# Two transformer layers: neighbourhood, latent and sliding-window attention, modulated norms, gated feed-forward

A Trainium2 kernel in Tile, and a series of changes to it. Each change is traced through the code, then its result is given.

The kernel keeps activations transposed, eight [128, 768] tiles of 512 latent and 256 context tokens, and runs two layers with modulated norms, attention and a gated feed-forward network. Projections split float32 operands into a rounded part and a remainder and add three matmul products in PSUM; ScalarE and VectorE evacuate the banks, GpSimd takes part of the elementwise work, and the sync queue issues most DMAs. `attend` interleaves the score front of one job with the weighted-sum back of the job before it, and calls `step` to advance projections and finishing work queued in `side_work`. All SBUF tiles come from one pool whose tags have fixed slot counts (`BUFS`), PSUM banks from tags "s", "t", "o" and "d". Tile derives the semaphores from the data dependencies; a tile waits for a slot of its tag in the order in which the code first writes that tag's tiles.

## The inputs

The reference program's inputs, by name, type and shape:

~~~text
x: float32 [1, 512, 1024]
c: float32 [1, 1024]
ctx: float32 [1, 256, 1024]
c_ctx: float32 [1024]
mod_w: float32 [2, 1024, 6144]
mod_b: float32 [2, 6144]
even_w_in: float32 [1, 1024, 1952]
mla_q_norm: float32 [1, 256]
mla_kv_norm: float32 [1, 128]
mla_w_q_up: float32 [1, 256, 768]
mla_w_uk: float32 [1, 8, 128, 64]
mla_w_uv: float32 [1, 8, 128, 64]
na_rel_bias: float32 [1, 8, 15, 31]
even_w_out: float32 [1, 1024, 1024]
odd_w_in: float32 [1, 1024, 1280]
swa_sinks: float32 [1, 16]
odd_w_out: float32 [1, 1024, 1024]
ffn_w_gate_up: float32 [2, 1024, 5632]
ffn_w_down: float32 [2, 2816, 1024]
final_norm: float32 [1024]
~~~

## The kernel

This version passes the check below.

~~~python
from collections import deque
from contextlib import ExitStack, contextmanager
import numpy as np
import concourse.bass as bass
from concourse import mybir
from concourse._compat import with_exitstack
F32 = mybir.dt.float32
F32R = mybir.dt.float32r
AF = mybir.ActivationFunctionType
ALU = mybir.AluOpType
AX = mybir.AxisListType
P = 128
D = 1024
KT = D // P
NL = 512
NX = 256
NT = NL + NX
GW = 64
CB = 16
NBLK = 4
EPS = 1e-6
BIG = -1e30
NFF = 22
CHUNKS = ((0, 6), (6, 6), (12, 5), (17, 5))
MLA_SCALE = 96.0 ** -0.5
LOWEST = -3.0e38
LATS = slice(0, NL)
CTXS = slice(NL, NT)
BUFS = dict(b=24, part=4, st=12, wr=3, wh=3, wl=3, p=8, ph=4, pl=4, sm=10, nb=2)
SIZES = dict(b=3072, st=3072, p=3072, nb=3072, wr=4096, wh=4096, wl=4096, ph=2048, pl=2048, sm=96)
PBUFS = dict(s=3, t=2, o=1, d=2)
LAG = 1
EV = "ldr"
WHEN = 1
QF, Q1, SW0 = 1, 1, 10
NR = "nb"
LATER = 300
PE_MODS = ((0, 1), (0, 4))
SCALES = (1, 1, 1, 1, 0, 0, 0, 0)
KEEP = 1
OUTQ = 1
E0, E1, EF = 1, 1, 0
ORDER = ("q", "q01", "q2k", "nm")
COPY = ("vva", "vva", "vva")
L3 = 50
SCHED = dict(auto_bufs=True)
TURN = ("t", "ttd", "ttd")
LOWER = 50
HB = 0
HF = 0
LOE = {(0, 2, 0): None, (0, 2, 1): 1, (0, 5, 0): None, (0, 5, 1): 1, (1, 2, 0): None, (1, 2, 1): None, (1, 5, 0): None, (1, 5, 1): None}
PATTERN = ("fbsfbsfbsfs",) * 3
BG = ((1, 2, 1, 1, 0), 4, (2, 0), (0, 0))
STEPS = ((6, 10, 8, 10), 3, 4)
HALVES = (slice(0, 256), slice(256, 512))
SWAP8 = [(i // 16) * 16 + (i % 16 + 8) % 16 for i in range(32)]
SWAP16 = [(i + 16) % 32 for i in range(32)]
def span(n):
    return max(0, n - 1), min(NBLK, n + 2)
@with_exitstack
def hybrid_kernel(ctx: ExitStack, tc, I, out):
    nc = tc.nc
    sb = ctx.enter_context(tc.tile_pool(name="sb", bufs=1))
    ps = ctx.enter_context(tc.tile_pool(name="ps", bufs=1, space=bass.MemoryType.PSUM))
    dr = ctx.enter_context(tc.tile_pool(name="dr", bufs=1, space=bass.MemoryType.DRAM))
    count = [0]
    def T(tag, shape, dt=F32):
        count[0] += 1
        if tag not in SIZES:
            return sb.tile(shape, dt, tag=tag, name=f"{tag}_{count[0]}", bufs=BUFS.get(tag, 1))
        n = int(np.prod(shape[1:]))
        t = sb.tile([P, SIZES[tag] // (2 if dt == mybir.dt.bfloat16 else 4)], dt, tag=tag, name=f"{tag}_{count[0]}",
                    bufs=BUFS[tag])[: shape[0], :n]
        if len(shape) == 3:
            t = t.rearrange("p (a b) -> p a b", a=shape[1])
        return t
    def B(dt=F32, tag="b"):
        return T(tag, [P, NT], dt)
    def PS(tag):
        count[0] += 1
        return ps.tile([P, 512], F32, tag=tag, name=f"ps{tag}_{count[0]}", bufs=PBUFS[tag])
    ring = [0]
    def PG():
        ring[0] += 1
        return PS("stsdtsd"[ring[0] % 7])
    def dma(o, i):
        return nc.sync.dma_start(f(o), f(i))
    V, S, G, PE = nc.vector, nc.scalar, nc.gpsimd, nc.tensor
    def f(ap):
        return ap.bitcast(F32) if ap.dtype == F32R else ap
    def const(name, shape, dt=F32):
        t = T(name if dt is F32 else "nb", shape, F32)
        dma(t, I[name])
        if dt is F32:
            return t
        r = T(name + "_r", shape, dt)
        S.copy(r, t)
        return r
    cond_col, pick = T("cond_col", [P, KT, 32]), T("pick", [P, 2])
    dma(cond_col, I["cond_col"])
    dma(pick, I["pick"])
    cond = T("cond", [P, 2, D])
    X = [B() for _ in range(KT)]
    for k in range(KT):
        dma(X[k][:, LATS], I["xc"][k, :, LATS])
    modb = const("modb", [P, 96])
    ident_r = const("ident", [P, P], F32R)
    def load_cond():
        for v in range(2):
            dma(cond[:, v, :], I["cond"][v].partition_broadcast(P))
            S.activation(cond[:, v, :], cond[:, v, :], AF.Silu)
    ident = f(ident_r)
    eps = T("eps", [P, 1])
    V.memset(eps, EPS)
    ones = T("ones", [P, P])
    V.memset(ones, 1.0)
    zeros = T("zeros", [P, 1])
    G.memset(zeros, 0.0)
    S.activation(cond_col, cond_col, AF.Silu)
    MOD = {}
    dense = [True]
    def mods_pe(l, comp, get):
        one = float(comp in (1, 4))
        for v in range(2):
            MOD[l, comp, v] = T(f"mod{l}{comp}{v}", [P, 8])
        for c in range(4):
            o = get()
            for k in range(KT):
                if k % 2 == 0:
                    w = T("st", [P, 512]) if comp == 1 else T(("ph", "pl")[k // 2 % 2], [P, 512])
                    dma(w, I["mod_wp"][PE_MODS.index((l, comp)), c, k // 2])
                g = slice(32 * (k % 4), 32 * (k % 4) + 32)
                PE.matmul(o[g, :NX], cond_col[:, k], w[:, NX * (k % 2) : NX * (k % 2) + NX], start=k < 4, stop=k > 3)
            t, d = T("p", [P, NX]), get()
            S.copy(t, o[:, :NX])
            for m in range(2):
                PE.matmul(d[:, 2 * m : 2 * m + 2], t[:, m * P : (m + 1) * P], pick, start=True, stop=True)
            for v in range(2):
                r = MOD[l, comp, v][:, 2 * c : 2 * c + 2]
                at = l * 48 + comp * 8 + 2 * c
                V.scalar_tensor_tensor(r, d[:, :4].rearrange("p (m x) -> p m x", x=2)[:, :, v], one,
                                       modb[:, at : at + 2], op0=ALU.add, op1=ALU.add)
                for m in range(2):
                    MOD[l, comp, v, 2 * c + m] = r[:, m : m + 1]
            yield
    def mod_tile(l, comp, m, vecs):
        at, ts, one = l * 48 + comp * 8 + m, {}, float(comp in (1, 4))
        for v in vecs:
            if m == 0:
                MOD[l, comp, v] = T(f"mod{l}{comp}{v}", [P, 8])
            ts[v] = MOD[l, comp, v][:, m : m + 1]
        if dense[0]:
            rs, ws = [], []
            for i in range(2):
                w, c = T(("ph", "pl")[i], [P, 512]), slice(512 * i, 512 * i + 512)
                dma(w, I["mod_w"][at, :, c])
                if 0 in vecs:
                    junk = T("p", [P, 512], mybir.dt.bfloat16)
                    V.tensor_tensor_reduce(out=junk, in0=w, in1=cond[:, 0, c], op0=ALU.mult, op1=ALU.add, scale=1.0,
                                           scalar=ts[0] if i else 0.0, accum_out=ts[0])
                ws.append(w)
            if 0 in vecs:
                V.scalar_tensor_tensor(ts[0], ts[0], one, modb[:, at : at + 1], op0=ALU.add, op1=ALU.add)
                MOD[l, comp, 0, m] = ts[0]
                yield
            if 1 in vecs:
                for i, w in enumerate(ws):
                    rs.append(T("part", [P, 1]))
                    G.tensor_tensor(w, w, cond[:, 1, 512 * i : 512 * i + 512], op=ALU.mult)
                    S.activation(w, w, AF.Identity, accum_out=rs[i])
                V.tensor_tensor(ts[1], rs[0], rs[1], op=ALU.add)
                V.scalar_tensor_tensor(ts[1], ts[1], one, modb[:, at : at + 1], op0=ALU.add, op1=ALU.add)
                MOD[l, comp, 1, m] = ts[1]
                yield
            return
        w = T("wr", [P, D])
        dma(w, I["mod_w"][at])
        for v, t in ts.items():
            junk = T("pl", [P, D], mybir.dt.bfloat16)
            V.tensor_tensor_reduce(out=junk, in0=w, in1=cond[:, v, :], op0=ALU.mult, op1=ALU.add, scale=1.0, scalar=0.0,
                                   accum_out=t)
            V.scalar_tensor_tensor(t, t, one, modb[:, at : at + 1], op0=ALU.add, op1=ALU.add)
            MOD[l, comp, v, m] = t
            yield
    def component(l, comp):
        if (l, comp) in PE_MODS:
            yield from mods_pe(l, comp, PG if dense[0] else PQ)
            return
        for m in range(KT):
            yield from mod_tile(l, comp, m, (0, 1))
    def all_mods():
        for comp in (2, 4, 3, 5):
            yield from component(0, comp)
        for comp in (1, 0):
            yield from component(1, comp)
        for comp in (2, 4, 3, 5):
            for m in range(KT):
                yield from mod_tile(1, comp, m, (0,))
    mods = all_mods()
    def bg(n=1):
        for _ in range(n):
            next(mods, None)
    def mod(*which):
        while which not in MOD:
            bg()
        return MOD[which]
    def load_w(src, kt, m, eng=None, tag=None):
        r = T("wr", [P, kt * m])
        dma(r, src)
        h, lo = (B(F32R, tag)[:, : kt * m] if tag else T(x, [P, kt * m], F32R) for x in ("wh", "wl"))
        S.copy(h, r)
        (G if eng else V).tensor_tensor(lo, r, f(h), op=ALU.subtract)
        return tuple(x.rearrange("p (k m) -> p k m", k=kt) for x in (h, lo))
    def mm3(outs, w, mov, first=True, last=True):
        wh, wl = w
        n = len(mov)
        for o, c in outs:
            for k, (mh, ml) in enumerate(mov):
                PE.matmul(o, wh[:, k], mh[:, c], start=first and k == 0, stop=False)
                PE.matmul(o, wh[:, k], ml[:, c], start=False, stop=False)
                PE.matmul(o, wl[:, k], mh[:, c], start=False, stop=last and k == n - 1)
    def banks(cols, get, rows=P):
        return [(get()[:rows, : c.stop - c.start], c) for c in cols]
    def PQ():
        return PS("d")
    outs = [0, None]
    def PO():
        if PBUFS["o"] > 1:
            return PS("o")[:, :NX]
        outs[0] += 1
        return outs[1][:, HALVES[outs[0] % 2]]
    def split(src, eng=None, dst=None):
        p, n = src.shape
        h, lo = dst or (B(F32R), B(F32R))
        S.copy(h[:p, :n], src)
        (eng or V).tensor_tensor(lo[:p, :n], src, f(h[:p, :n]), op=ALU.subtract)
        return h, lo
    def square_sum(acc, src, c, tag="p", eng=None):
        n = c.stop - c.start
        t = B(tag=tag)
        S.activation(t[:, :n], src[:, c], AF.Square)
        if acc is None:
            return t
        (eng or V).tensor_tensor(acc[:, :n], acc[:, :n], t[:, :n], op=ALU.add)
        return acc
    def rstd(acc, nfeat, c, r, get=PQ, tag="p"):
        n = c.stop - c.start
        m, d = n // P, get()
        col, diag = T("sm", [P, 6, 2]), B(tag=tag)
        col = col.rearrange("p a b -> p (a b)")[:, :m]
        for i in range(m):
            PE.matmul(d[:, i : i + 1], acc[:, i * P : (i + 1) * P], ones[:, :1], start=True, stop=True)
        S.activation(col, d[:, :m], AF.Sqrt, bias=eps, scale=1.0 / nfeat)
        V.reciprocal(col, col)
        V.tensor_tensor(diag[:, :n].rearrange("p (a b) -> p a b", b=P), ident.unsqueeze(1).to_broadcast([P, m, P]),
                        col.unsqueeze(2).to_broadcast([P, m, P]), op=ALU.mult)
        for i in range(0, n, 512):
            w = min(512, n - i)
            d = get()
            PE.matmul(d[:, :w], ones, diag[:, i : i + w], start=True, stop=True)
            S.copy(r[:, c.start + i : c.start + i + w], d[:, :w])
    def rms(srcs, c, r, get=PQ, tag="p"):
        acc = None
        for s in srcs:
            acc = square_sum(acc, s, c, tag)
        rstd(acc, P * len(srcs), c, r, get, tag)
    def modulate(dst, src, k, r, l, comp, v, c, eng=None):
        t = B(tag="p")
        h, lo = dst
        sc, sh = mod(l, comp + 1, v, k), mod(l, comp, v, k)
        V.scalar_tensor_tensor(t[:, c], src[:, c], sc, r[:, c], op0=ALU.mult, op1=ALU.mult)
        S.activation(h[:, c], t[:, c], AF.Identity, bias=sh, scale=1.0)
        V.scalar_tensor_tensor(lo[:, c], t[:, c], sh, f(h[:, c]), op0=ALU.add, op1=ALU.subtract)
    class Norm:
        def __init__(self, src, use, eng=None):
            self.src, self.use, self.eng, self.acc, self.r = src, use, eng, None, None
        def add(self, k, c):
            self.acc = square_sum(self.acc if k else None, self.src[k], c, eng=self.eng)
        def rest(self, acc, c, v):
            self.r = self.r or B(tag=NR)
            rstd(acc, D, c, self.r, PG)
            yield
            for k in range(KT):
                self.use(k, self.r, c, v)
                yield
    def modulated(src, l, comp, eng=None):
        res = []
        def use(k, r, c, v):
            if k == len(res):
                res.append((B(F32R), B(F32R)))
            modulate(res[k], src[k], k, r, l, comp, v, c, eng)
        return Norm(src, use, eng), res
    def rope(dst, src, tabs, swap, scale=1.0, tag="b", eng=None):
        p = src.shape[0]
        x, y = B(tag=tag), B(tag=tag)
        S.activation(x[:p, LATS], src, AF.Copy, scale=scale)
        V.stream_shuffle(y[:p, LATS], x[:p, LATS], mask=swap)
        eng = eng or G
        eng.tensor_tensor(x[:p, LATS], x[:p, LATS], tabs[:p, 0, :], op=ALU.mult)
        eng.tensor_tensor(y[:p, LATS], y[:p, LATS], tabs[:p, 1, :], op=ALU.mult)
        eng.tensor_tensor(dst, x[:p, LATS], y[:p, LATS], op=ALU.add)
    def finish_pair(po, dn, nq):
        rc, hl = T("sm", [P, 6, 2]), T("sm", [P, 6, 4], F32R)
        h, lo = (hl.rearrange("p q (s x) -> p q s x", x=2)[:, :nq, :, x] for x in range(2))
        V.reciprocal(rc[:, :nq], dn[:, :nq])
        V.tensor_copy(h, rc[:, :nq])
        V.tensor_tensor(lo, rc[:, :nq], f(h), op=ALU.subtract)
        for q0, n in ((0, 4), (4, 2))[: 1 if nq == 4 else 2]:
            c = slice(q0 * P, (q0 + n) * P)
            d = PS("t")
            for i in range(n):
                PE.matmul(d[:4, i * P : (i + 1) * P], hl[:, q0 + i, :], ident_r, start=True, stop=True)
            rows = T("pl", [P, 512], F32R)
            S.copy(rows[:4, : n * P], d[:4, : n * P])
            d = PS("t")
            PE.matmul(d[:, : n * P], sel, rows[:4, : n * P], start=True, stop=True)
            V.tensor_tensor(po[:, c], po[:, c], d[:, : n * P], op=ALU.mult)
    turns, phase = [0], [0]
    def copy(dst, src):
        turns[1:] = [turns[1] + 1] if turns[1:] else [1]
        if COPY[phase[0]][turns[1] % len(COPY[phase[0]])] == "v":
            V.tensor_copy(dst, src)
        else:
            S.copy(dst, src)
    def turned(blocks):
        n = len(blocks) * P
        turns[0] += 1
        o = PS(TURN[phase[0]][turns[0] % len(TURN[phase[0]])])
        for i, b in enumerate(blocks):
            PE.transpose(o[:, i * P : (i + 1) * P], b, ident)
        t = T(("ph", "pl")[turns[0] % 2], [P, 512])
        copy(t[:, :n], o[:, :n])
        return t
    def units_of(blocks, qtiles):
        units, cur = [], []
        for kt in sorted({kt for _, kt in blocks}, key=lambda kt: (kt < 4, kt)):
            qs = [q for q in qtiles if (q, kt) in blocks]
            if len(cur) + len(qs) > 4:
                units.append(cur)
                cur = []
            cur += [(kt, q) for q in qs]
        return units + [cur]
    def weighted(o, lanes):
        us = [units_of(blocks, qs) for _, blocks, qs in lanes]
        for n in range(len(us[0])):
            parts = [turned([blocks[q, kt] for kt, q in us[i][n]]) for i, (_, blocks, _) in enumerate(lanes)]
            at = 0
            while at < len(us[0][n]):
                for i, (v, _, qs) in enumerate(lanes):
                    kt, q = us[i][n][at]
                    w = sum(1 for x in us[i][n] if x[0] == kt)
                    r = slice(64 * i, 64 * i + 64)
                    c = slice((q - qs[0]) * P, (q - qs[0] + w) * P)
                    first, last = (n, at) == (0, 0), n == len(us[i]) - 1 and at + w == len(us[i][n])
                    PE.matmul(o[r, c], v(kt), parts[i][:, at * P : (at + w) * P], start=first, stop=last)
                at += w
            yield
    def exps(p, c, nm, dn):
        S.activation(p[:, c], p[:, c], AF.Exp, bias=nm, scale=-1.0, accum_out=dn)
    def take(p, c, s, bias, start, nm):
        V.tensor_tensor_reduce(out=p[:, c], in0=s, in1=bias, op0=ALU.add, op1=ALU.min, scale=-1.0, scalar=start,
                               accum_out=nm)
    class Head:
        def __init__(self, side, scores, v, reach, bias, start, sums, mins):
            self.side, self.scores, self.v, self.reach, self.bias, self.start = side, scores, v, reach, bias, start
            self.dn = lambda q: sums[:, q, side : side + 1]
            self.mx = lambda q: mins[:, q, side : side + 1]
    def latent_lane(h, qs, blocks):
        sc = PS("s")
        for i, n in enumerate(qs):
            h.scores(sc[:, i * NX : (i + 1) * NX], n, CTXS)
        for i, n in enumerate(qs):
            a, z = h.reach(n)
            w = (z - a) * P
            s = PS("s")[:, :w]
            h.scores(s, n, slice(a * P, z * P))
            p = B(tag="p")
            take(p, slice(w, w + NX), sc[:, i * NX : (i + 1) * NX], zeros.to_broadcast([P, NX]), h.start, h.mx(n))
            take(p, slice(0, w), s, h.bias(n), h.mx(n), h.mx(n))
            exps(p, slice(0, w + NX), h.mx(n), h.dn(n))
            for j, kt in enumerate([*range(a, z), 4, 5]):
                blocks[n, kt] = p[:, j * P : (j + 1) * P]
            yield True
    def context_lane(h, qs, blocks):
        sc, p = PS("s"), B(tag="p")
        for i, n in enumerate(qs):
            c = slice(i * NX, (i + 1) * NX)
            h.scores(sc[:, c], n, CTXS)
            take(p, c, sc[:, c], zeros.to_broadcast([P, NX]), -LOWEST, h.mx(n))
            exps(p, c, h.mx(n), h.dn(n))
            for j in range(2):
                blocks[n, 4 + j] = p[:, i * NX + j * P : i * NX + (j + 1) * P]
        yield True
    def job(lanes, use, then=None):
        all_blocks = [{} for _ in lanes]
        for (h, qs), blocks in zip(lanes, all_blocks):
            yield from (latent_lane if qs[0] < 4 else context_lane)(h, qs, blocks)
        yield False
        o = PO()
        yield from weighted(o, [(h.v, blocks, qs) for (h, qs), blocks in zip(lanes, all_blocks)])
        use(o)
        if then:
            beside(then)
    def pair_jobs(hs, po, ctx_q, then):
        for qs in (((4, 5),) if ctx_q else ()) + ((0, 1), (2, 3)):
            c = slice(qs[0] * P, qs[0] * P + NX)
            yield job([(h, qs) for h in hs], lambda o, c=c: S.copy(po[:, c], o), then if qs[0] == 2 else None)
    def head_jobs(h, po, then):
        r = slice(64 * h.side, 64 * h.side + 64)
        for qs in ((4,), (5,)), ((0, 1), (2, 3)):
            def use(o, qs=qs):
                for i, x in enumerate(qs):
                    c = slice(x[0] * P, (x[-1] + 1) * P)
                    S.copy(po[r, c], o[64 * i : 64 * i + 64, : c.stop - c.start])
            yield job([(h, x) for x in qs], use, then if qs[0][0] == 0 else None)
    @contextmanager
    def shifted(by):
        tc.cur_priority += by
        yield
        tc.cur_priority -= by
    side_work, lower = deque(), [LOWER]
    def step(n=1):
        for _ in range(n):
            while side_work:
                try:
                    with shifted(lower[0]):
                        next(side_work[0])
                    break
                except StopIteration:
                    side_work.popleft()
    def drain(gen=None):
        while side_work and (gen is None or gen in side_work):
            step()
    rate, len_jobs = [(0, 0)], [1]
    def attend(jobs, lag=LAG):
        todo = deque()
        outs[1] = PS("o") if PBUFS["o"] == 1 else None
        for j in jobs:
            n, units = rate[0]
            bg(int(len_jobs[0] * units) - int((len_jobs[0] - 1) * units))
            len_jobs[0] += 1
            pattern = PATTERN[phase[0]]
            sides, back, front = pattern.count("s"), todo.popleft() if len(todo) >= lag else None, True
            i = 0
            for x in pattern:
                if x == "s":
                    step((i + 1) * n // sides - i * n // sides)
                    i += 1
                elif x == "f":
                    front = front and next(j)
                elif back:
                    back = None if next(back, back) is back else back
            while front:
                front = next(j)
            if back:
                for _ in back:
                    pass
            todo.append(j)
        for j in todo:
            for _ in j:
                pass
    def new_q():
        return [T("st", [P, NT], F32R) for _ in range(2)]
    def new_k():
        return [(T("st", [P, NT], F32R), T("st", [P, NT], F32R)) for _ in range(2)]
    def put_q(ts, scale):
        def use(src, c):
            for side, t in enumerate(ts):
                r, x = slice(64 * side, 64 * side + 64), slice(64 - 64 * side, 128 - 64 * side)
                if scale is None:
                    S.copy(t[r, c], src[r])
                    G.tensor_tensor(t[x, c], src[r], f(t[r, c]), op=ALU.subtract)
                    continue
                S.activation(t[r, c], src[r], AF.Copy, scale=scale)
                V.scalar_tensor_tensor(t[x, c], src[r], scale, f(t[r, c]), op0=ALU.mult, op1=ALU.subtract)
        return use
    def put_k(ks):
        def use(src, c):
            for side, (k1, k2) in enumerate(ks):
                r, x = slice(64 * side, 64 * side + 64), slice(64 - 64 * side, 128 - 64 * side)
                S.copy(k1[r, c], src[r])
                S.copy(k1[x, c], src[r])
                V.tensor_tensor(k2[r, c], src[r], f(k1[r, c]), op=ALU.subtract)
                V.tensor_tensor(k2[x, c], src[r], f(k1[r, c]), op=ALU.subtract)
        return use
    def put(t, rows=P, scale=1.0):
        def use(src, c):
            S.activation(t[:rows, c], src, AF.Copy, scale=scale)
        return use
    def stacked_scores(t1, ks):
        def scores(o, q, keys):
            x = t1[:, q * P : (q + 1) * P]
            PE.matmul(o, x, ks[0][:, keys], start=True, stop=False)
            PE.matmul(o, x, ks[1][:, keys], start=False, stop=True)
        return scores
    r = B(tag="nb")
    rms(X, LATS, r, lambda: PS("t"))
    A = [(B(F32R), B(F32R)) for _ in range(KT)]
    def load_start(k):
        w = T("wr", [P, 768])
        dma(w, I["w_start"][k])
        return split(w, dst=(T("wh", [P, 768], F32R), T("wl", [P, 768], F32R)))
    def three(o, a, b, first, last):
        PE.matmul(o, a[0], b[0], start=first, stop=False)
        PE.matmul(o, a[0], b[1], start=False, stop=False)
        PE.matmul(o, a[1], b[0], start=False, stop=last)
    def start_products(k, c, ov, oqk):
        w = load_start(k)
        wv = [x[:, :512] for x in w]
        for i, o in enumerate(ov):
            tok = slice(c.start + i * P, c.start + (i + 1) * P)
            three(o, [x[:, tok] for x in A[k]], wv, k == 0, k == KT - 1)
        for i, o in enumerate(oqk):
            three(o, [x[:, 512 + i * P : 640 + i * P] for x in w], [x[:, c] for x in A[k]], k == 0, k == KT - 1)
    def project(src, use, cols=(LATS, CTXS), m=P, every=2, eng=None, w=None, get=PQ):
        w = w or load_w(src, KT, m, eng)
        for c in cols:
            o, _ = banks([c], get, m)[0]
            for k in range(KT):
                mm3([(o, c)], (w[0][:, k : k + 1], w[1][:, k : k + 1]), A[k : k + 1], k == 0, k == KT - 1)
                if k % every == every - 1:
                    yield
            use(o, c)
    def put_vs(vs, kt, o):
        for p in range(4):
            copy(vs[p][:, kt * P : (kt + 1) * P], o[:, p * P : (p + 1) * P])
    def keys_of(v, side):
        return lambda kt: v[:, kt * P + 64 * side : kt * P + 64 * side + 64]
    ov = [PS("s"), PS("s"), PS("s"), PS("t")]
    oqk = [PS("d"), PS("d")]
    turn = [0]
    def PM():
        turn[0] += 1
        return PS("ot"[turn[0] % 2])
    scales = mods_pe(0, 1, PM)
    for k in range(KT):
        for _ in range(SCALES[k]):
            next(scales)
        if k == 0:
            load_cond()
        shift = mod_tile(0, 0, k, (0, 1))
        next(shift)
        modulate(A[k], X[k], k, r, 0, 0, 0, LATS)
        if WHEN == 0:
            next(shift)
        if WHEN == 3 and k:
            next(last)
        last = shift
        start_products(k, LATS, ov, oqk)
        if WHEN == 1:
            next(shift)
    if WHEN == 3:
        next(last)
    sel = const("sel", [4, P], F32R)
    VN = [B() for _ in range(4)]
    sets = [(new_q(), new_k()) for _ in range(2)]
    put_q(sets[0][0], 0.125)(oqk[0], LATS)
    put_k(sets[0][1])(oqk[1], LATS)
    for t in range(4):
        put_vs(VN, t, ov[t])
    first = [project(I["w_in0"][1], put_q(sets[1][0], 0.125)), project(I["w_in0"][5], put_k(sets[1][1]))]
    for g in first:
        for _ in range(4):
            next(g)
    tc.cur_priority += LATER
    for k in range(KT):
        dma(X[k][:, CTXS], I["xc"][k, :, CTXS])
    rms(X, CTXS, r, lambda: PS("t"))
    for k in range(KT):
        modulate(A[k], X[k], k, r, 0, 0, 1, CTXS)
    tc.cur_priority -= LATER
    ov = [PS("s"), PS("s")]
    oqk = [PS("s")[:, :NX], PS("t")[:, :NX]]
    for k in range(KT):
        start_products(k, CTXS, ov, oqk)
    put_q(sets[0][0], 0.125)(oqk[0], CTXS)
    put_k(sets[0][1])(oqk[1], CTXS)
    for t in range(2):
        put_vs(VN, 4 + t, ov[t])
    def beside(gen):
        side_work.append(gen)
        return gen
    def nb_tiles(h):
        ts = [T("nb", [P, 640]) for _ in range(2)]
        for i in range(2):
            dma(ts[i], I["nb"][h, i])
        cut = (slice(0, 256), slice(256, 640), slice(0, 384), slice(384, 640))
        return lambda n: ts[n // 2][:, cut[n]]
    def put_rope(t, tabs, swap, rows=P, scale=1.0, tag="b", eng=None):
        def use(src, c):
            if c is LATS:
                rope(t[:rows, c], src, tabs, swap, scale, tag, eng)
            else:
                S.activation(t[:rows, c], src, AF.Copy, scale=scale)
        return use
    def gained(groups):
        d, m = PQ(), NT // P
        n = m * len(groups)
        col = T("sm", [P, 6, 2]).rearrange("p a b -> p (a b)")[:, :n]
        for i, (tiles, _) in enumerate(groups):
            acc = None
            for t in tiles:
                s = B()
                S.activation(s, t, AF.Square, scale=(P * len(tiles)) ** -0.5)
                if acc is not None:
                    V.tensor_tensor(s, s, acc, op=ALU.add)
                acc = s
            for j in range(m):
                PE.matmul(d[:, i * m + j : i * m + j + 1], acc[:, j * P : (j + 1) * P], ones[:, :1], start=True, stop=True)
        S.activation(col, d[:, :n], AF.Sqrt, bias=eps)
        V.reciprocal(col, col)
        yield
        for i, (tiles, g0) in enumerate(groups):
            diag, r = B(), B()
            V.tensor_tensor(diag.rearrange("p (a b) -> p a b", b=P), ident.unsqueeze(1).to_broadcast([P, m, P]),
                            col[:, i * m : i * m + m].unsqueeze(2).to_broadcast([P, m, P]), op=ALU.mult)
            for c in (LATS, CTXS):
                d = PQ()
                PE.matmul(d[:, : c.stop - c.start], ones, diag[:, c], start=True, stop=True)
                S.copy(r[:, c], d[:, : c.stop - c.start])
            res = []
            for j, t in enumerate(tiles):
                V.scalar_tensor_tensor(t, t, gains[:, g0 + j : g0 + j + 1], r, op0=ALU.mult, op1=ALU.mult)
                res.append(split(t, V))
            groups[i] = res
            yield
    rope0 = const("rope0", [P, 2, NL])
    gains = const("mla_gain", [P, 3])
    ON, lat_raw, kr = [], [None] * 3, []
    def na_operands(p):
        sets.append((new_q(), new_k()))
        yield from project(I["w_in0"][p], put_q(sets[p][0], 0.125))
        yield from project(I["w_in0"][p + 4], put_k(sets[p][1]))
    def latent_raw(i):
        lat_raw[i] = B()
        yield from project(I["w_in0"][8 + i], put(lat_raw[i]))
    def finish(po, sums, nq):
        finish_pair(po, sums, nq)
        yield
    def cut(w, a, m):
        return w[0][:, :, a : a + m], w[1][:, :, a : a + m]
    def up(w, mov, use):
        for c in (LATS, CTXS):
            o = banks([c], PQ)
            mm3(o, w, mov)
            use(*o[0])
            yield
    VM, KR, QR, KA, QA, ready = [], [], [], [], ([], []), []
    kn, qn, wu = [], [], {}
    ROPE, NOPE, USED = (slice(64, 96), slice(32, 64)), (slice(0, 64), slice(64, 128)), (slice(0, 96), slice(0, 128))
    def latent_key():
        kr.append(B())
        yield from project(I["w_kr"], put_rope(kr[0], rope0, SWAP8, 32, tag="p"), m=32)
    def latent_norms():
        groups = [(lat_raw[2:], 2), (lat_raw[:2], 0)]
        yield from gained(groups)
        wu["ckv"], wu["cq"] = groups
    def mla_prepare():
        wu["kv"] = load_w(I["w_ukv"], 2, 512, G)
        w = load_w(I["w_qr"], 2, 256, G)
        wu["qn"] = load_w(I["w_qn"], 2, 512, G)
        KR.extend(split(kr[0][:32, :NT], V))
        VM.extend(B() for _ in range(4))
        yield
        yield from pair_ups(0)
        for i in range(2):
            t = B()
            yield from up(cut(w, i * P, P), wu["cq"], put_rope(t, rope0, SWAP8, scale=MLA_SCALE, eng=V if "r" in EV and i == 0 else None))
            QR.append(split(t, V))
            if i == 0:
                ready.append(latent_operands(0))
    def pair_ups(p):
        kn.append(B())
        qn.append(B())
        wk = wu["kv"]
        yield from up(cut((wk[0][:, 0:1], wk[1][:, 0:1]), p * P, P), wu["ckv"], put(kn[p]))
        yield from up(cut(wu["qn"], p * P, P), wu["cq"], put(qn[p], scale=MLA_SCALE))
        for t0, n in ((0, 4), (4, 2)):
            o = PQ()
            for i in range(n):
                tok = slice((t0 + i) * P, (t0 + i + 1) * P)
                three(o[:, i * P : (i + 1) * P], [x[:, tok] for x in wu["ckv"][0]],
                      [x[:, 1, p * P : (p + 1) * P] for x in wk], True, True)
            copy(VM[p][:, t0 * P : (t0 + n) * P], o[:, : n * P])
            yield
    def latent_operands(h):
        p, s = divmod(h, 2)
        r, u = NOPE[s], USED[s]
        rr = slice(32 * (h % 4), 32 * (h % 4) + 32)
        if p < 2:
            if p == 0:
                KA.append([T("st", [P, NT], F32R) for _ in range(2)])
            QA[s].append([T("st", [P, NT], F32R) for _ in range(2)])
            for t in [*(KA[s] if p == 0 else ()), *QA[s][p]] if s else ():
                (V if "z" in EV else G).memset(f(t[:32]), 0.0)
            if p == 0:
                for i in range(2):
                    V.tensor_copy(KA[s][i][ROPE[s]], KR[i][:32])
        (ka, kc), (qa, qb) = KA[s], QA[s][p % 2]
        for x, (hi, lo) in ((kn[p], (ka, kc)), (qn[p], (qa, qb))):
            S.copy(hi[r], x[r])
            (V if "l" in EV and p < 1 else G).tensor_tensor(lo[r], x[r], f(hi[r]), op=ALU.subtract)
        for t, x in zip((qa, qb), QR[h // 4]):
            if "d" in EV:
                dma(t[ROPE[s]], x[rr])
            else:
                G.dma_start(t[ROPE[s]], x[rr])
        def scores(o, q, keys):
            q = slice(q * P, (q + 1) * P)
            PE.matmul(o, qa[u, q], ka[u, keys], start=True, stop=False)
            PE.matmul(o, qb[u, q], ka[u, keys], start=False, stop=False)
            PE.matmul(o, qa[u, q], kc[u, keys], start=False, stop=True)
        return scores
    def na_jobs():
        for p in range(4):
            if p == 3:
                lower[0] = L3
            gs = []
            for x in ORDER[p]:
                if x == "q":
                    gs = [beside(g) for g in (first if p == 0 else (na_operands(p + 1),))]
                else:
                    beside(latent_raw(int(x)) if x in "012" else {"k": latent_key, "n": latent_norms, "m": mla_prepare}[x]())
            rate[0] = STEPS[0][p], BG[0][p]
            po = B()
            sums, mins = T("sm", [P, 6, 2]), T("sm", [P, 6, 2])
            hs = []
            for s in range(2):
                t1, ks = sets[p]
                hs.append(Head(s, stacked_scores(t1[s], ks[s]), keys_of(VN[p], s), span, nb_tiles(2 * p + s), -LOWEST, sums, mins))
            yield from pair_jobs(hs, po, True, finish(po, sums, 6))
            for g in gs:
                drain(g)
            ON.append(po)
    dense[0] = False
    attend(na_jobs())
    drain()
    OM, O, ONE, OME = [], [], V, (V, V, V, V)
    def mla_jobs():
        phase[0], lower[0] = 1, LOWER
        rate[0] = STEPS[1], BG[0][4]
        ready.append(latent_operands(1))
        for h in range(8):
            p, s = divmod(h, 2)
            if s == 0:
                g = beside(pair_ups(p + 1)) if p < 3 else None
                po = B()
                sums, mins = T("sm", [P, 6, 2]), T("sm", [P, 6, 2])
            yield from head_jobs(Head(s, ready[h], keys_of(VM[p], s), lambda n: (0, 4), lambda n: zeros.to_broadcast([P, NL]),
                                      -LOWEST, sums, mins), po, finish(po, sums, 6) if s else None)
            if s == 0 and g:
                drain(g)
            if h < 6:
                ready.append(latent_operands(h + 2))
            if h == 6:
                O.extend(split(o, ONE) for o in ON)
            if s == 1:
                OM.append(po)
    attend(mla_jobs())
    drain()
    dense[0] = True
    H = []
    for k in range(KT):
        t = B()
        dma(t, I["xc"][k])
        H.append(t)
    O += [split(o, OME[i], (B(F32R, "st"), B(F32R, "st"))) for i, o in enumerate(OM)]
    def add_residual(m, o, l, comp, v, c, dst=None):
        g = mod(l, comp, v, m)
        if dst is None or v:
            V.scalar_tensor_tensor((dst or H[m])[:, c], o, g, H[m][:, c], op0=ALU.mult, op1=ALU.add)
            return
        d = dst[:, c].rearrange("p (r n c) -> p n r c", n=4, r=8)
        for n in range(NBLK):
            b = slice(n * P, (n + 1) * P)
            V.scalar_tensor_tensor(d[:, n], o[:, b].rearrange("p (r c) -> p r c", r=8), g,
                                   H[m][:, b].rearrange("p (r c) -> p r c", r=8), op0=ALU.mult, op1=ALU.add)
    def output(src, mov, l, comp, streams, norm, units, dst=None, keep=False):
        rest, kept = iter(()), []
        for i, (c, v) in enumerate(streams):
            for m in range(KT):
                w = kept[m] if keep and i else load_w(src(m), len(mov), P, LOE[l, comp, i], "b" if keep else None)
                if keep and i == 0:
                    kept.append(w)
                o = banks([c], PG)
                mm3(o, w, mov)
                add_residual(m, o[0][0], l, comp, v, c, dst and dst[m])
                norm.add(m, c)
                next(rest, None)
                bg(units[i])
            for _ in rest:
                pass
            rest = norm.rest(norm.acc, c, v)
        for _ in rest:
            pass
    STREAMS0 = ((LATS, 0), (CTXS, 1))
    STREAMS1 = ((HALVES[0], 0), (HALVES[1], 0))
    norm, a = modulated(H, 0, 3)
    output(lambda m: I["w_out0"][m], O, 0, 2, STREAMS0, norm, BG[2])
    def ffn(l, a, streams, new, norm):
        wide = [c for c, _ in streams] if l == 0 else [LATS]
        for ci, (k0, kc) in enumerate(CHUNKS):
            hs = []
            for j in range(k0, k0 + kc):
                cols = [c for c, _ in streams] if j < 2 else wide
                s = B(tag="p")
                dst = [B(F32R, "st") for i in range(2)]
                og = banks(cols, PG)
                mm3(og, load_w(I["w_gu"][l, j, 0], KT, P), a)
                for o, c in og:
                    S.activation(s[:, c], o, AF.Silu)
                ou = banks(cols, PG)
                mm3(ou, load_w(I["w_gu"][l, j, 1], KT, P), a)
                for o, c in ou:
                    V.tensor_tensor(s[:, c], s[:, c], o, op=ALU.mult)
                    S.copy(dst[0][:, c], s[:, c])
                    V.tensor_tensor(dst[1][:, c], s[:, c], f(dst[0][:, c]), op=ALU.subtract)
                hs.append(dst)
                bg(BG[1])
            src = lambda m: I["w_dn"][l, m, :, k0 * P : (k0 + kc) * P]
            if ci < len(CHUNKS) - 1:
                for m in range(KT):
                    o = banks(wide, PG)
                    mm3(o, load_w(src(m), kc, P), hs)
                    for i, (x, c) in enumerate(o):
                        add_residual(m, x, l, 5, i, c)
            else:
                while new is not None and len(new) < KT:
                    new.append(B())
                output(src, hs, l, 5, streams, norm, BG[3], new, KEEP and new is None)
    new = []
    norm, A = modulated(new, 1, 0, G if E0 else None)
    ffn(0, a, STREAMS0, new, norm)
    H = new
    parked = []
    for k in range(KT):
        t = dr.tile([P, NL], F32, name=f"parked{k}")
        dma(t, H[k][:, LATS])
        parked.append(t)
    rope1 = T("rope0", [P, 2, NL])
    dma(rope1, I["rope1"])
    mask = T("nb", [P, 384])
    dma(mask, I["swa_mask"])
    sink_bc = const("sink_bc", [P, 16])
    sink_neg = T("sink_neg", [P, 16])
    V.tensor_scalar(sink_neg, sink_bc, -1.0, None, op0=ALU.mult)
    sets = {}
    def swa_queries(p, every=1, get=PQ):
        q, sets[p] = B(), new_q()
        yield from project(I["w_in1"][p], put_rope(q, rope1, SWAP16, scale=0.125), (LATS,), every=every, get=get)
        put_q(sets[p], None)(q[:, LATS], LATS)
    k32, v32, KS = B(), B(), new_k()
    kv = [load_w(I["w_in1"][8 + i], KT, P) for i in range(2)]
    kv_use = put_rope(k32, rope1, SWAP16), put(v32)
    for i in range(2):
        beside(project(None, kv_use[i], (LATS,), w=kv[i], get=PG))
    if QF:
        beside(swa_queries(0, get=PG))
    drain()
    for i in range(2):
        beside(project(None, kv_use[i], (CTXS,), w=kv[i], get=PG))
    for p in range(QF, Q1):
        beside(swa_queries(p, get=PG))
    drain()
    put_k(KS)(k32, slice(0, NT))
    VS = B()
    for t0, n in ((0, 4), (4, 2)):
        o = PS("t")
        for i in range(n):
            PE.transpose(o[:, i * P : (i + 1) * P], v32[:, (t0 + i) * P : (t0 + i + 1) * P], ident)
        copy(VS[:, t0 * P : (t0 + n) * P], o[:, : n * P])
    def swa_bias(n):
        a, z = span(n)
        return mask[:, (a - n + 1) * P : (z - n + 1) * P]
    OS, O = [], []
    def swa_finish(p, po, sums, mins):
        extra = T("sm", [P, 4, 2])
        for s in range(2):
            S.activation(extra[:, :, s], mins[:, :4, s], AF.Exp, bias=sink_bc[:, 2 * p + s : 2 * p + s + 1], scale=1.0)
        V.tensor_tensor(sums[:, :4], sums[:, :4], extra, op=ALU.add)
        finish_pair(po, sums, 4)
        yield
    def swa_jobs():
        for p in range(8):
            kv = p // 4
            rate[0] = STEPS[2] if p else SW0, 0
            gs = [beside(swa_queries(q)) for q in range(Q1 if p == 0 else p + 2, min(p + 3, 8))]
            po = B()
            sums, mins = T("sm", [P, 6, 2]), T("sm", [P, 6, 2])
            hs = [Head(s, stacked_scores(sets[p][s], KS[kv]), keys_of(VS, kv), span, swa_bias,
                       sink_neg[:, 2 * p + s : 2 * p + s + 1], sums, mins) for s in range(2)]
            yield from pair_jobs(hs, po, False, swa_finish(p, po, sums, mins))
            for g in gs:
                drain(g)
            OS.append(po)
    phase[0] = 2
    rate[0] = STEPS[2], 0
    attend(swa_jobs())
    drain()
    H = []
    for k in range(KT):
        t = B()
        dma(t[:, LATS], parked[k])
        H.append(t)
    O = [split(o[:, LATS], dst=(B(F32R, "st"), B(F32R))) for o in OS]
    norm, a = modulated(H, 1, 3, G if E1 else None)
    output(lambda m: I["w_out1"][m], O, 1, 2, STREAMS1, norm, (0, 0))
    def finished(m, r, c, v):
        o = B(tag="p")
        V.scalar_tensor_tensor(o[:, c], H[m][:, c], fn[:, m : m + 1], r[:, c], op0=ALU.mult, op1=ALU.mult)
        (nc.sync, nc.scalar)[m % 2 if OUTQ else 0].dma_start(out[m, :, c], o[:, c])
    fn = const("final_norm", [P, 8])
    ffn(1, a, STREAMS1, None, Norm(H, finished, G if EF else None))
def _panels(w, m=P):
    k, n = w.shape
    return np.ascontiguousarray(w.reshape(k // P, P, n // m, m).transpose(2, 1, 0, 3)).reshape(n // m, P, -1)
def _rope_table(pos, half, rep):
    inv = (np.float32(10000.0) ** (-np.arange(0, half, 2, dtype=np.float32) / np.float32(half))).astype(np.float32)
    rows = []
    for x in pos:
        ang = inv[:, None] * x.astype(np.float32)[None, :]
        c, s = np.cos(ang), np.sin(ang)
        rows.append(np.stack([np.concatenate([c, c]), np.concatenate([-s, s])], axis=1))
    return np.ascontiguousarray(np.tile(np.concatenate(rows), (rep, 1, 1)).astype(np.float32))
def _arrange(a):
    t = np.arange(NL)
    n, rr, cc = t // 128, (t // CB) % 8, t % CB
    perm = rr * GW + n * CB + cc
    r = {}
    xc = np.concatenate([a["x"][0][perm], a["ctx"][0]], axis=0)
    r["xc"] = xc.T.reshape(KT, P, NT)
    r["cond"] = np.concatenate([a["c"], a["c_ctx"][None]], axis=0)
    r["cond_col"] = np.pad(r["cond"].reshape(2, KT, P).transpose(2, 1, 0), ((0, 0), (0, 0), (0, 30)))
    w = [a["mod_w"][l, :, c * D : c * D + D].reshape(4, 2, P, 4, NX).transpose(3, 0, 2, 1, 4) for l, c in PE_MODS]
    r["mod_wp"] = np.stack(w).reshape(-1, 4, 4, P, 512)
    r["pick"] = np.arange(P)[:, None] % 32 == np.arange(2)
    r["mod_w"] = a["mod_w"].transpose(0, 2, 1).reshape(96, P, D)
    r["modb"] = a["mod_b"].reshape(96, P).T
    w = a["even_w_in"][0]
    mla, na = w[:, :416], w[:, 416:]
    r["w_in0"] = _panels(np.concatenate([na[:, :1024], mla[:, :384]], axis=1))
    r["w_kr"] = _panels(mla[:, 384:], 32)[0]
    r["w_start"] = np.concatenate([na[:, 1024:], na[:, :128], na[:, 512:640]], axis=1).reshape(KT, P, 768)
    qu = a["mla_w_q_up"][0].reshape(256, 8, 96)
    r["w_qn"] = _panels(qu[:, :, :64].reshape(256, 512), 512)[0]
    r["w_qr"] = _panels(qu[:, :, 64:].reshape(256, 256), 256)[0]
    uk = a["mla_w_uk"][0].transpose(1, 0, 2).reshape(P, 512)
    uv = a["mla_w_uv"][0].transpose(1, 0, 2).reshape(P, 512)
    r["w_ukv"] = np.concatenate([uk, uv], axis=1)
    r["mla_gain"] = np.concatenate([a["mla_q_norm"][0].reshape(2, P), a["mla_kv_norm"]], axis=0).T
    r["rope0"] = _rope_table((perm // GW, perm % GW), 16, 4)
    r["rope1"] = _rope_table((t // GW, t % GW), 32, 2)
    bias = np.pad(a["na_rel_bias"][0], ((0, 0), (0, 0), (0, 1)), constant_values=BIG)
    u = np.arange(P)
    ur, uc = u // CB, u % CB
    tiles = []
    for qb in range(NBLK):
        for kb in range(*span(qb)):
            qc, kc = qb * CB + uc[:, None], kb * CB + uc[None, :]
            start = np.clip(qc - 8, 0, GW - 16)
            ok = (kc >= start) & (kc < start + 16)
            tiles.append(bias[:, ur[None, :] - ur[:, None] + 7, np.where(ok, kc - qc + 15, 31)])
    r["nb"] = np.concatenate(tiles, axis=2).reshape(8, P, 2, 640).transpose(0, 2, 1, 3)
    r["w_out0"] = _panels(np.concatenate([a["even_w_out"][0][512:], a["even_w_out"][0][:512]], axis=0))
    gu = a["ffn_w_gate_up"].reshape(2, KT, P, 2, NFF, P)
    r["w_gu"] = gu.transpose(0, 4, 3, 2, 1, 5).reshape(2, NFF, 2, P, 1024)
    dn = a["ffn_w_down"].reshape(2, NFF, P, KT, P)
    r["w_dn"] = dn.transpose(0, 3, 2, 1, 4).reshape(2, KT, P, NFF * P)
    r["w_in1"] = _panels(a["odd_w_in"][0])
    r["w_out1"] = _panels(a["odd_w_out"][0])
    s = a["swa_sinks"][0]
    r["sink_bc"] = np.tile(s[None], (P, 1))
    d = u[:, None] - u[None, :]
    prev, nxt = np.where(d <= 0, 0, BIG), np.where(d >= 0, 0, BIG)
    r["swa_mask"] = np.concatenate([prev, 0 * d, nxt], axis=1)
    r["final_norm"] = a["final_norm"].reshape(8, P).T
    r["ident"] = np.eye(P)
    r["sel"] = (np.arange(4)[:, None] // 2 == u[None, :] // 64).astype(np.float32)
    return {k: np.ascontiguousarray(x, dtype=np.float32) for k, x in r.items()}
_INS = ['x', 'c', 'ctx', 'c_ctx', 'mod_w', 'mod_b', 'even_w_in', 'mla_q_norm', 'mla_kv_norm', 'mla_w_q_up',
        'mla_w_uk', 'mla_w_uv', 'na_rel_bias', 'even_w_out', 'odd_w_in', 'swa_sinks', 'odd_w_out',
        'ffn_w_gate_up', 'ffn_w_down', 'final_norm']
_OUTS = [((1, 512, 1024), 'float32')]
def kernel(**inputs):
    import numpy as _np
    import concourse.bacc as _bacc
    import concourse.tile as _tile
    from concourse import mybir as _mybir
    from concourse.bass_utils import run_bass_kernel_spmd as _run
    nc = _bacc.Bacc("TRN2", target_bir_lowering=False, num_devices=1)
    arrays, args = {}, {}
    for name, a in _arrange({n: _np.asarray(inputs[n]) for n in _INS}).items():
        arrays[f"in_{name}_dram"] = a
        args[name] = nc.dram_tensor(f"in_{name}_dram", a.shape, _mybir.dt.from_np(a.dtype), kind="ExternalInput").ap()
    out = nc.dram_tensor("out_0_dram", (KT, P, NL), F32, kind="ExternalOutput").ap()
    with _tile.TileContext(nc, **SCHED) as tc:
        hybrid_kernel(tc, args, out)
    r = _run(nc, [arrays], core_ids=[0])
    got = r.results[0]["out_0_dram"].reshape(D, NL)
    return _np.ascontiguousarray(got.T)[None]
~~~

## The check

Each version is built for the chip and then run in the instruction-level simulator with its race detector on. The run must end, and the outputs must be finite and agree with the reference within bounds. A version can fail by a data race (a PSUM bank conflict among them), a semaphore race, a deadlock, NaN or inf, wrong values, a read of memory that it has not written, or a refusal by the build. The simulator fills memory that was never written with NaN and refuses most reads of bytes that still belong to an earlier tile. Tile gives a tile its slot at its first write; tiles of one tag take their slots in the order in which the code first writes them, while other ready work may be reordered; a deadlock over slots is found when the kernel is built.

## Change 1, to the kernel above

~~~diff
--- before.py
+++ after.py
@@ -27,12 +27,11 @@
 LATS = slice(0, NL)
 CTXS = slice(NL, NT)
 BUFS = dict(b=24, part=4, st=12, wr=3, wh=3, wl=3, p=8, ph=4, pl=4, sm=10, nb=2)
-SIZES = dict(b=3072, st=3072, p=3072, nb=3072, wr=4096, wh=4096, wl=4096, ph=2048, pl=2048, sm=96)
 PBUFS = dict(s=3, t=2, o=1, d=2)
 LAG = 1
 EV = "ldr"
 WHEN = 1
-QF, Q1, SW0 = 1, 1, 10
+QF = 1
 NR = "nb"
 LATER = 300
 PE_MODS = ((0, 1), (0, 4))
@@ -43,7 +42,7 @@
 ORDER = ("q", "q01", "q2k", "nm")
 COPY = ("vva", "vva", "vva")
 L3 = 50
-SCHED = dict(auto_bufs=True)
+SCHED = dict(schedule_with_timeline_sim=True)
 TURN = ("t", "ttd", "ttd")
 LOWER = 50
 HB = 0
@@ -60,20 +59,13 @@
 @with_exitstack
 def hybrid_kernel(ctx: ExitStack, tc, I, out):
     nc = tc.nc
-    sb = ctx.enter_context(tc.tile_pool(name="sb", bufs=1))
+    sb = ctx.enter_context(tc.tile_pool(name="sb"))
     ps = ctx.enter_context(tc.tile_pool(name="ps", bufs=1, space=bass.MemoryType.PSUM))
     dr = ctx.enter_context(tc.tile_pool(name="dr", bufs=1, space=bass.MemoryType.DRAM))
     count = [0]
     def T(tag, shape, dt=F32):
         count[0] += 1
-        if tag not in SIZES:
-            return sb.tile(shape, dt, tag=tag, name=f"{tag}_{count[0]}", bufs=BUFS.get(tag, 1))
-        n = int(np.prod(shape[1:]))
-        t = sb.tile([P, SIZES[tag] // (2 if dt == mybir.dt.bfloat16 else 4)], dt, tag=tag, name=f"{tag}_{count[0]}",
-                    bufs=BUFS[tag])[: shape[0], :n]
-        if len(shape) == 3:
-            t = t.rearrange("p (a b) -> p a b", a=shape[1])
-        return t
+        return sb.tile(shape, dt, tag=tag, name=f"{tag}_{count[0]}", bufs=BUFS.get(tag, 1))
     def B(dt=F32, tag="b"):
         return T(tag, [P, NT], dt)
     def PS(tag):
@@ -859,7 +851,7 @@
     drain()
     for i in range(2):
         beside(project(None, kv_use[i], (CTXS,), w=kv[i], get=PG))
-    for p in range(QF, Q1):
+    for p in range(QF, 2):
         beside(swa_queries(p, get=PG))
     drain()
     put_k(KS)(k32, slice(0, NT))
@@ -883,14 +875,13 @@
     def swa_jobs():
         for p in range(8):
             kv = p // 4
-            rate[0] = STEPS[2] if p else SW0, 0
-            gs = [beside(swa_queries(q)) for q in range(Q1 if p == 0 else p + 2, min(p + 3, 8))]
+            g = beside(swa_queries(p + 2)) if p < 6 else None
             po = B()
             sums, mins = T("sm", [P, 6, 2]), T("sm", [P, 6, 2])
             hs = [Head(s, stacked_scores(sets[p][s], KS[kv]), keys_of(VS, kv), span, swa_bias,
                        sink_neg[:, 2 * p + s : 2 * p + s + 1], sums, mins) for s in range(2)]
             yield from pair_jobs(hs, po, False, swa_finish(p, po, sums, mins))
-            for g in gs:
+            if g:
                 drain(g)
             OS.append(po)
     phase[0] = 2
~~~

The change drops `SIZES` and the pool's `bufs`, replaces `auto_bufs` with timeline-sim scheduling, projects pair 1's queries before `attend`, and queues `swa_queries(p + 2)` during pair `p`. Two things are to be checked: whether tiles of differing shapes under one tag fit the slots and SBUF that `BUFS` gives them, and whether the "b" and "st" slots that `swa_queries(p + 2)` needs can always come free.

`T` passes `bufs=BUFS.get(tag, 1)` on every call, so the pool's own count decides nothing. A tag's slots are as large as its largest tile: 3072 bytes for "b", "st", "p" and "nb", 4096 for "wr", "wh" and "wl", 2048 for "ph" and "pl", 96 for "sm". That is 195,520 bytes per partition, and the other tags add about 16,100. The Trainium skill's SBUF page leaves about 208 KiB, so all fit.

In "st", `KS` holds four and three pairs' queries six: ten of twelve. In "b", `A` holds 16, `VS` one and each pair's `po` one. Pair 5's `rope` meets four `po`: 16 + 1 + 4 + 3 = 24.

Pair 6's meets five, so `x` and `y` take the last slots and `q` waits for `A`. The last readers of `A`, the matmuls of `swa_queries(7)`, need weight slots and a "d" bank. Writing `x` returns pair 6's bank, and the `turned` tiles on "d" ahead belong to pair 4, whose queries are long written. None needs pair 6's `q`, so `A` is released.

Verdict: it passes the check.

Result: the version passed the check.

## Change 2, to the kernel above

~~~diff
--- before.py
+++ after.py
@@ -32,7 +32,8 @@
 LAG = 1
 EV = "ldr"
 WHEN = 1
-QF, Q1, SW0 = 1, 1, 10
+QF = 1
+LQ, EACH = 50, 0
 NR = "nb"
 LATER = 300
 PE_MODS = ((0, 1), (0, 4))
@@ -43,7 +44,8 @@
 ORDER = ("q", "q01", "q2k", "nm")
 COPY = ("vva", "vva", "vva")
 L3 = 50
-SCHED = dict(auto_bufs=True)
+FREE = ()
+SCHED = dict(schedule_with_timeline_sim=True, auto_bufs=True)
 TURN = ("t", "ttd", "ttd")
 LOWER = 50
 HB = 0
@@ -51,7 +53,7 @@
 LOE = {(0, 2, 0): None, (0, 2, 1): 1, (0, 5, 0): None, (0, 5, 1): 1, (1, 2, 0): None, (1, 2, 1): None, (1, 5, 0): None, (1, 5, 1): None}
 PATTERN = ("fbsfbsfbsfs",) * 3
 BG = ((1, 2, 1, 1, 0), 4, (2, 0), (0, 0))
-STEPS = ((6, 10, 8, 10), 3, 4)
+STEPS = ((6, 10, 8, 10), 3, 3)
 HALVES = (slice(0, 256), slice(256, 512))
 SWAP8 = [(i // 16) * 16 + (i % 16 + 8) % 16 for i in range(32)]
 SWAP16 = [(i + 16) % 32 for i in range(32)]
@@ -70,7 +72,7 @@
             return sb.tile(shape, dt, tag=tag, name=f"{tag}_{count[0]}", bufs=BUFS.get(tag, 1))
         n = int(np.prod(shape[1:]))
         t = sb.tile([P, SIZES[tag] // (2 if dt == mybir.dt.bfloat16 else 4)], dt, tag=tag, name=f"{tag}_{count[0]}",
-                    bufs=BUFS[tag])[: shape[0], :n]
+                    bufs=None if tag in FREE else BUFS[tag])[: shape[0], :n]
         if len(shape) == 3:
             t = t.rearrange("p (a b) -> p a b", a=shape[1])
         return t
@@ -859,8 +861,6 @@
     drain()
     for i in range(2):
         beside(project(None, kv_use[i], (CTXS,), w=kv[i], get=PG))
-    for p in range(QF, Q1):
-        beside(swa_queries(p, get=PG))
     drain()
     put_k(KS)(k32, slice(0, NT))
     VS = B()
@@ -883,17 +883,21 @@
     def swa_jobs():
         for p in range(8):
             kv = p // 4
-            rate[0] = STEPS[2] if p else SW0, 0
-            gs = [beside(swa_queries(q)) for q in range(Q1 if p == 0 else p + 2, min(p + 3, 8))]
             po = B()
             sums, mins = T("sm", [P, 6, 2]), T("sm", [P, 6, 2])
             hs = [Head(s, stacked_scores(sets[p][s], KS[kv]), keys_of(VS, kv), span, swa_bias,
                        sink_neg[:, 2 * p + s : 2 * p + s + 1], sums, mins) for s in range(2)]
             yield from pair_jobs(hs, po, False, swa_finish(p, po, sums, mins))
-            for g in gs:
-                drain(g)
             OS.append(po)
     phase[0] = 2
+    lower[0] = LQ
+    for p in range(QF, 8):
+        beside(swa_queries(p))
+        if EACH:
+            drain()
+            lower[0] += EACH
+    drain()
+    lower[0] = LOWER
     rate[0] = STEPS[2], 0
     attend(swa_jobs())
     drain()
~~~

The change moves `swa_queries` for pairs 1 to 7 ahead of `attend`, drained at priority offset `LQ`, adds timeline-sim scheduling and an empty `FREE`, and lowers the last `STEPS` entry. Two things are to be checked: whether sixteen query tiles and the four of `KS` can pass through twelve "st" slots, and whether early pairs can get their "b" and "d" slots while later `put_q` writes wait.

In code order "st" is first written by `sets[0]` (two tiles), `KS` (four) and `sets[1]` to `sets[3]` (six): twelve slots. `put_q` for `sets[4]` then waits until the scores of pair 0 have read `sets[0]`, and `sets[5]` to `sets[7]` wait for pairs 1 to 3. No attention job writes "st", so no pair stands behind a waiting `put_q` in that tag.

Each waiting `put_q` holds one `q`. With `A` (16), `VS`, three held `q` and the `x`, `y` and `q` of pair 7, "b" counts 23 of 24. The last matmuls on `A` need no "st" slot, so `A` goes; `VS`, four `q` and eight `po` then make 13.

On "d", `rope` reads each bank once, in `S.activation(x[:p, LATS], src, AF.Copy, scale=scale)`, so a bank returns before `put_q`. All seven projections pass the two banks, and pair 0's `turned` tiles follow. Pair 0 completes and releases `sets[0]`. Three steps per job still issue each `swa_finish` in the next pair's second job: seven of ten "sm" slots.

Verdict: it passes the check.

Result: the version passed the check.

## Change 3, on top of change 1

~~~diff
--- before.py
+++ after.py
@@ -32,6 +32,7 @@
 EV = "ldr"
 WHEN = 1
 QF = 1
+SW = (8, 4) + (4, 3) * 7
 NR = "nb"
 LATER = 300
 PE_MODS = ((0, 1), (0, 4))
@@ -59,13 +60,13 @@
 @with_exitstack
 def hybrid_kernel(ctx: ExitStack, tc, I, out):
     nc = tc.nc
-    sb = ctx.enter_context(tc.tile_pool(name="sb"))
+    sb = ctx.enter_context(tc.tile_pool(name="sb", bufs=1))
     ps = ctx.enter_context(tc.tile_pool(name="ps", bufs=1, space=bass.MemoryType.PSUM))
     dr = ctx.enter_context(tc.tile_pool(name="dr", bufs=1, space=bass.MemoryType.DRAM))
     count = [0]
     def T(tag, shape, dt=F32):
         count[0] += 1
-        return sb.tile(shape, dt, tag=tag, name=f"{tag}_{count[0]}", bufs=BUFS.get(tag, 1))
+        return sb.tile(shape, dt, tag=tag, name=f"{tag}_{count[0]}", bufs=None if tag in ('wr', 'wh', 'wl', 'ph', 'pl') else BUFS.get(tag, 1))
     def B(dt=F32, tag="b"):
         return T(tag, [P, NT], dt)
     def PS(tag):
@@ -851,8 +852,6 @@
     drain()
     for i in range(2):
         beside(project(None, kv_use[i], (CTXS,), w=kv[i], get=PG))
-    for p in range(QF, 2):
-        beside(swa_queries(p, get=PG))
     drain()
     put_k(KS)(k32, slice(0, NT))
     VS = B()
@@ -875,17 +874,18 @@
     def swa_jobs():
         for p in range(8):
             kv = p // 4
-            g = beside(swa_queries(p + 2)) if p < 6 else None
+            if p:
+                drain(queries[p])
             po = B()
             sums, mins = T("sm", [P, 6, 2]), T("sm", [P, 6, 2])
             hs = [Head(s, stacked_scores(sets[p][s], KS[kv]), keys_of(VS, kv), span, swa_bias,
                        sink_neg[:, 2 * p + s : 2 * p + s + 1], sums, mins) for s in range(2)]
-            yield from pair_jobs(hs, po, False, swa_finish(p, po, sums, mins))
-            if g:
-                drain(g)
+            for i, j in enumerate(pair_jobs(hs, po, False, swa_finish(p, po, sums, mins))):
+                rate[0] = SW[2 * p + i], 0
+                yield j
             OS.append(po)
     phase[0] = 2
-    rate[0] = STEPS[2], 0
+    queries = [None] + [beside(swa_queries(p)) for p in range(1, 8)]
     attend(swa_jobs())
     drain()
     H = []
~~~

The change passes `bufs=None` for the five weight tags in a pool with `bufs=1`, queues all remaining `swa_queries` before `attend`, drains `queries[p]` ahead of pair `p`, and takes rates from `SW`. Two things are to be checked: whether "wh" and "wl" have slots for both `kv` weights and the `wu` weights held together, and whether each `swa_finish` frees its "sm" slots before later pairs need them.

`bufs=None` gives the five weight tags no count of their own, so each takes the pool's `bufs=1`. `mla_prepare` keeps `wu["kv"]`, `w` and `wu["qn"]` together, three "wh" tiles for one slot, so that place fails. `swa_finish(0)` is appended behind `swa_queries(2)` to `swa_queries(7)`, and `sums` and `mins` of six pairs need twelve of ten "sm" slots, so the second fails too. Both lie behind an earlier place, `first`.

`first` holds two projections, and four `next(g)` calls take each through its `LATS` matmuls only. The first keeps its "wh" tile for its `CTXS` matmuls, which are issued later, as side work of `na_jobs`. The second's `S.copy(h, r)` needs that same single slot.

The first projection's `CTXS` bank is a "d" tile, first written after the second's `LATS` bank, also "d". So the copy waits for the slot, the slot for the `CTXS` matmuls, these for the second's bank, and that bank for the copy. The "wh" tiles of `mla_prepare` stand behind the second projection's in that tag, and the sliding-window pairs depend on the results of pair 1, which needs `sets[1]`, whose keys the second projection writes, so neither later place is reached.

Verdict: it deadlocks.

Result: the version deadlocked.

~~~text
DeadlockException: Deadlock detected!
Tile rope0_2015_10164 (needed by I-10165, InstDMACopy from kernel.py::80) is waiting for a slot of tag 'rope0' of pool 'sb' (bufs=1); all of that tag's slots are held by rope0_239_972.
Tile wr_215_808 (needed by I-809, InstDMACopy from kernel.py::80) is waiting for a slot of tag 'wr' of pool 'sb' (bufs=1); all of that tag's slots are held by wr_187_699.
Tile wh_188_701 (needed by I-703, InstTensorCopy from kernel.py::204) is waiting for a slot of tag 'wh' of pool 'sb' (bufs=1); all of that tag's slots are held by wh_184_670.
Tile nb_247_984 (needed by I-986, InstDMACopy from kernel.py::80) is waiting for a slot of tag 'nb' of pool 'sb' (bufs=2); all of that tag's slots are held by nb_245_980, nb_246_981.
[cut]
~~~
